# A change to a kernel

A Trainium2 kernel in raw Bass. Each change is traced through the code before it is run; then its result is given, and at the end why.

## The inputs

From the reference program:

~~~python
D_MODEL = 1024
BATCH = 1
SEQ = 512
DEPTH = 1
DEC_BATCH = 1
DEC_SEQ = 256
PAST_LEN = 128
HEAD_DIM = 64
A_Q_HEADS = 8
A_KV_HEADS = 2
A_GROUP = A_Q_HEADS // A_KV_HEADS
B_WINDOWS = (128, 512, 2048)
B_DILATIONS = (1, 4, 16)
B_N_GROUPS = len(B_WINDOWS)
B_HEADS_PER_GROUP = 4
B_HEADS = B_N_GROUPS * B_HEADS_PER_GROUP
D_FF = 4 * D_MODEL
GRID_W = 64
AXIAL_THETA = 10000.0
PARTIAL_THETA = 500000.0
PARTIAL_ROPE_DIM = HEAD_DIM // 4
Q_BLOCK = 128
EPS = 1e-6
A_Q_W = A_Q_HEADS * HEAD_DIM
A_KV_W = A_KV_HEADS * HEAD_DIM
B_W = B_HEADS * HEAD_DIM
B_OUT_W = B_HEADS_PER_GROUP * HEAD_DIM
IN_SPLITS = (A_Q_W, A_KV_W, A_KV_W, B_W, B_W, B_W, D_MODEL, D_MODEL)
IN_W = sum(IN_SPLITS)
kernel_name = "hybrid_axial_gqa_dilated_encoder"
_drawn_inputs = setup_inputs
def setup_inputs(seed: int = 0) -> dict:
    key = jax.random.key(seed)
    ks = jax.random.split(key, 13)
    f32 = jnp.float32
    def w(k, shape, fan_in):
        return jax.random.normal(k, shape, f32) * (fan_in ** -0.5)
    def gain(k, shape):
        return 1.0 + 0.02 * jax.random.normal(k, shape, f32)
    return {
        "x_prompt": jax.random.normal(ks[0], (BATCH, SEQ, D_MODEL), f32),
        "x_sample": jax.random.normal(ks[1], (DEC_BATCH, DEC_SEQ, D_MODEL), f32),
        "w_in": w(ks[2], (DEPTH, D_MODEL, IN_W), D_MODEL),
        "w_a_out": w(ks[3], (DEPTH, A_Q_W, D_MODEL), A_Q_W),
        "w_b_out": w(ks[4], (DEPTH, B_OUT_W, D_MODEL), B_OUT_W),
        "w_out": w(ks[5], (DEPTH, D_MODEL, D_MODEL), D_MODEL),
        "g_mix": gain(ks[6], (DEPTH, D_MODEL)),
        "q_gain": gain(ks[7], (DEPTH, HEAD_DIM)),
        "k_gain": gain(ks[8], (DEPTH, HEAD_DIM)),
        "g_mlp": gain(ks[9], (DEPTH, D_MODEL)),
        "w_up": w(ks[10], (DEPTH, D_MODEL, D_FF), D_MODEL),
        "w_down": w(ks[11], (DEPTH, D_FF, D_MODEL), D_FF),
        "g_final": gain(ks[12], (D_MODEL,)),
    }
def setup_inputs(seed=0):
    import zlib
    import numpy as np
    out = dict(_drawn_inputs(seed))
    spreads = {}
    factors = {'g_mix': 8.0, 'q_gain': 8.0, 'k_gain': 8.0, 'g_mlp': 9.121, 'g_final': 8.251}
    for name, (base, spread) in spreads.items():
        noise = np.random.default_rng([zlib.crc32(name.encode()), seed]).standard_normal(out[name].shape)
        drawn = base * np.exp(spread * noise) if base else spread * noise
        out[name] = __import__('jax').numpy.asarray(drawn.astype(out[name].dtype))
    for name, factor in factors.items():
        out[name] = (out[name] * factor).astype(out[name].dtype)
    return out
~~~

## The kernel

This version passes the check below. Parts that the changes do not touch are left out, as marked.

~~~python
from contextlib import ExitStack
import numpy as np
import concourse.bass as bass
from concourse import mybir
F32 = mybir.dt.float32
F32R = mybir.dt.float32r
ALU = mybir.AluOpType
ACT = mybir.ActivationFunctionType
AX_X = mybir.AxisListType.X
P = 128
D = 1024
KC = D // P
TILES, PROMPT_TILES = 6, 4
TOK = TILES * P
PROMPT, SAMPLE = 512, 256
HALF = TOK // 2
HD = 64
A_HEADS, A_KV, A_GROUP = 8, 2, 4
B_HEADS, B_GROUPS = 4, 3
FF = 4096
COLS = 512
EPS = 1e-6
SCALE = HD ** -0.5
RING = 16
MLP_STEPS = FF // COLS
# ... lines 26 to 31 stand in the diff
STAT_B = TILES * B_HEADS
STATS = STAT_A + B_GROUPS * STAT_B
def weight_blocks():
    def full(name, matrix, col, rows):
        return (name, [[(matrix, k * P, col, COLS, 0, 0, P)] for k in range(rows // P)])
    def head_pairs(name, matrix, col):
        return (name, [[(matrix, (x * A_GROUP + g) * HD, col, COLS, 0, x * HD, HD) for x in range(A_KV)]
                       for g in range(A_GROUP)])
# ... lines 40 to 46 stand in the diff
    gate_b = [full(f"gb{j}", "w_in", G_B + j * COLS, D) for j in range(2)]
# ... lines 48 to 53 left out
    branch_a, band, classes = [], [], []
# ... lines 55 to 69 left out
def make_schedule():
    blocks = weight_blocks()
    sizes = {name: len(chunks) for name, chunks in blocks}
    owner = [name for name, chunks in blocks for _ in chunks]
    branch_a, band, classes = attention_units()
    steps, units, finished, turned, fresh = [], [], set(), set(), []
    state = {"cut": 0, "tick": 0}
# ... lines 77 to 82 left out
    def unit(name, i, count, rate=0, cut=2, between=None):
        need = len(owner) - owner[::-1].index(name)
        cuts(max(0, need - state["cut"]))
        assert state["cut"] >= need
        for j in range(rate - 1):
            steps.append(("part", name, i, sizes[name] * j // rate, sizes[name] * (j + 1) // rate))
            (between or attend)()
        steps.append(("unit", name, i))
        cuts(cut)
        if i == count - 1:
            finished.add(name)
# ... lines 94 to 100 stand in the diff
            return classes.pop(0)
# ... lines 102 to 112 left out
    def attend(count=1):
        for _ in range(count):
# ... lines 115 to 134 left out
            if 0 <= i - 2 < len(units):
# ... lines 136 to 143 stand in the diff
    waiting = []
    def turn_next():
        b, t = waiting.pop(0)
        steps.append(("turn_qk", b, t))
        fresh.append([(b, t), 0])
    def rotated_unit(name, t, rate=0):
        unit(name, t, TILES, rate)
        waiting.append((name, t))
        while len(waiting) > 2:
            turn_next()
# ... lines 154 to 183 stand in the diff
                unit(name, t, TILES, rate)
                if waiting:
# ... lines 186 to 239 left out
class Plan:
    def __init__(self):
        self.blocks, self.units, self.steps = make_schedule()
        self.chunks = [c for _, chunks in self.blocks for c in chunks]
        self.start, self.index, self.size = {}, {}, {}
        n = 0
        for b, (name, chunks) in enumerate(self.blocks):
            self.start[name], self.index[name], self.size[name] = n, b, len(chunks)
            n += len(chunks)
# ... lines 249 to 258 stand in the diff
                self.turn_no[s] = len(self.turn_no)
# ... lines 260 to 263 left out
        self.landed, self.landed_total = [], [0] * RING
# ... lines 265 to 269 left out
    for u, (branch, _, _) in enumerate(units):
# ... lines 271 to 275 left out
def build(nc, x_prompt, x_sample, w_in, w_a_out, w_b_out, w_out, g_mix, q_gain, k_gain, g_mlp, w_up,
          w_down, g_final, rope_a_tab, rope_b_tab, mask_tab, ident_tab, x_turned, g_turned, y_prompt, y_sample):
    plan = Plan()
    blocks, units, steps = plan.blocks, plan.units, plan.steps
    matrices = {"w_in": w_in[0], "w_a_out": w_a_out[0], "w_b_out": w_b_out[0], "w_out": w_out[0]}
# ... lines 281 to 287 left out
    with ExitStack() as ctx:
        def sb(stack, name, shape, dt=F32):
            return stack.enter_context(nc.sbuf_tensor(name, shape, dt))
        def sem(name):
            return ctx.enter_context(nc.semaphore(name))
        st = ExitStack()
        ring_whole = sb(st, "ring_whole", [P, RING, COLS])
# ... lines 295 to 299 left out
        ident = sb(ctx, "ident", [P, P])
        band_mask = sb(ctx, "band_mask", [P, 3 * P])
        class_mask = sb(ctx, "class_mask", [P, 3, 8])
        rope_qc = sb(ctx, "rope_qc", [P, PROMPT_TILES, HD])
        rope_qs = sb(ctx, "rope_qs", [P, PROMPT_TILES, HD])
        rope_kc = sb(ctx, "rope_kc", [P, PROMPT_TILES, HD])
        rope_ks = sb(ctx, "rope_ks", [P, PROMPT_TILES, HD])
        rope_b = sb(ctx, "rope_b", [P, 10, 2, 16])
# ... lines 308 to 312 left out
        x_eps = sb(ctx, "x_eps", [P, TILES])
        x_rms = sb(ctx, "x_rms", [P, TILES])
        x_rms_c = sb(ctx, "x_rms_c", [P, TILES])
        x_rms_row = sb(ctx, "x_rms_row", [P, TOK])
# ... lines 317 to 326 stand in the diff
        xT = sb(st, "xT", [P, KC, TOK])
        st.close()
        st = ExitStack()
        q_tok = sb(st, "q_tok", [P, TILES, A_HEADS * HD])
        k_hi = sb(st, "k_hi", [P, TOK], F32R)
# ... lines 332 to 341 stand in the diff
        st.close()
        st = ExitStack()
        sb(st, "hold_r", [P, 24576 // 4])
        rope_raw = sb(st, "rope_raw", [P, 2, PROMPT_TILES, HD])
# ... lines 346 to 353 stand in the diff
        o_b = sb(st, "o_b", [P, B_GROUPS, TILES, GW])
        st.close()
        st = ExitStack()
        sb(st, "hold_o", [P, (21504 + 12288) // 4])
        oTa_hi = sb(st, "oTa_hi", [P, 4, TOK], F32R)
# ... lines 359 to 365 stand in the diff
# ... lines 366 to 371 left out
        st = ExitStack()
# ... lines 373 to 392 left out
        def banks(name):
            return [ctx.enter_context(nc.psum_tensor(f"{name}{i}", [P, 512], F32)) for i in range(2)]
        unit_ps, score_ps, turn_ps, out_ps = banks("unit_ps"), banks("score_ps"), banks("turn_ps"), banks("out_ps")
        landed = [sem(f"landed{i}") for i in range(RING)]
        x_landed = [sem(f"x_landed{i}") for i in range(TILES)]
        ident_in = sem("ident_in")
# ... lines 399 to 405 left out
# ... lines 406 to 413 stand in the diff
# ... lines 414 to 419 left out
        unit_done = sem("unit_done")
        unit_free = [sem(f"unit_free{i}") for i in range(2)]
# ... lines 422 to 434 stand in the diff
# ... lines 435 to 464 left out
        def free_of(sems, n):
            return sems[n % 2], n // 2 + 1
# ... lines 467 to 469 left out
        def tokens_of(name, t):
            if name in ("v12", "qk1", "qk2"):
                return slice(t, PROMPT, 4) if t < PROMPT_TILES else slice(PROMPT + t - 4, TOK, 2)
# ... lines 473 to 479 stand in the diff
        def class_order(branch, t):
            return (int(branch) - 1) * TILES + t
# ... lines 482 to 488 stand in the diff
# ... lines 489 to 493 left out
        def _(sp):
# ... lines 495 to 501 stand in the diff
                        sp.dma_start(ring_whole[part:part + rows, n % RING, at:at + width],
                                     matrices[matrix][row:row + rows, col:col + width]).then_inc(landed[n % RING], 16)
# ... lines 504 to 562 left out
        def _(pe):
# ... lines 564 to 570 left out
            def unit(name, i, end):
                n = plan.unit_no[("unit", name, i)]
                begin = begun.get(n, 0)
                begun[n] = end
                if begin == 0:
                    wait_bank(pe, unit_free, n)
# ... lines 577 to 584 stand in the diff
                    for c in range(2):
                        pe.wait_ge(*free_of(turn_free, plan.turn_no[("turn_b", 1, c)]))
                for k in range(begin, end):
                    if i == 0:
                        pe.wait_ge(lo_cut, first_chunk + k + 1)
                    if name == "wo0" and i == 0:
                        pe.wait_ge(*((mix_ready_0, k + 1) if k < 4 else (mix_ready_1, k - 3)))
                    slot = (first_chunk + k) % RING
                    if token_major:
                        cols = tokens_of(name, i)
                        last = split_product(out[:, :], (act_hi[:, k, cols], act_lo[:, k, cols]), ring(slot),
                                             k == 0, k == size - 1)
                    else:
                        c, h = i // 2, i % 2
                        hi, lo = {"g": (act_hi, act_lo), "a": (oTa_hi, oTa_lo),
                                  "b": (oTb_hi, oTb_lo)}[name[0] if name[0] == "g" else name[1]]
                        cols = slice(h * HALF, (h + 1) * HALF)
# ... lines 602 to 608 stand in the diff
                    if p == 2:
                        pe.wait_ge(lo_cut, k + 1)
                    for t in range(TILES):
                        if p < 2 and t % 3 == 0:
                            pe.wait_ge((x_hi, x_lo)[p], 2 * k + t // 3 + 1)
# ... lines 614 to 627 stand in the diff
                for tt in {seg[1] + seg[2] - 1 for seg in segs}:
                    pe.wait_ge(*free_of(turn_free, plan.turn_no[("turn_qk", "kva", tt)]))
# ... lines 630 to 662 left out
            def turn_p(u):
# ... lines 664 to 669 left out
# ... lines 670 to 676 stand in the diff
                if branch == "A" and u % 2 == 0:
                    return
                pe.wait_ge(*free_of(turn_free, plan.turn_no[("turn_p", u)]))
                bank = out_ps[group[u] % 2]
# ... lines 681 to 726 left out
            for s in steps:
                kind = s[0]
                if kind == "unit":
# ... lines 730 to 740 stand in the diff
                                            ident[:, :])
# ... lines 742 to 749 stand in the diff
                        last = pe.matmul(turn_ps[n % 2][:, c * P:(c + 1) * P], x_rms[:, t:t + 1].broadcast_to([P, P]),
                                         ident[:, :], start=True, stop=True)
                    last.then_inc(turned, 1)
                elif kind == "turn2":
# ... lines 754 to 759 left out
                    last.then_inc(turned, 1)
                elif kind == "turn_qk":
# ... lines 762 to 768 stand in the diff
                                            tok[:, plan.qk_no[s] % TOK_BUFS, c * P:(c + 1) * P], ident[:, :])
                    last.then_inc(turned, 1)
# ... lines 771 to 801 left out
# ... lines 802 to 808 stand in the diff
            def cut_hi(slot):
                act.activation(ring_hi[:, slot, :], ring_whole[:, slot, :], ACT.Copy).then_inc(hi_cut, 1)
# ... lines 811 to 817 left out
            def norm(x_ap, junk, n):
                act.activation(junk, x_ap, ACT.Square, accum_out=ssq[:, n % 2:n % 2 + 1]).then_inc(squares, 1)
# ... lines 820 to 857 stand in the diff
                    act.activation(v_b[:, i, GW:], bank[:, :], ACT.Copy, scale=x_rms_c[:, i:i + 1]).then_inc(unit_free[n % 2], 1)
                elif name[0] == "g":
                    c, h = i // 2, i % 2
                    part = gate[:, c, h * HALF:(h + 1) * HALF]
                    act.wait_ge(*free_of(unit_free, n))
                    act.activation(part, part, ACT.Tanh, scale=0.5).then_inc(gate_ready, 1)
            for s in steps:
# ... lines 865 to 876 left out
                elif kind == "norm":
                    t = s[1]
                    act.wait_ge(x_landed[t], 16)
                    act.activation(x_in[:, t, :], x_in[:, t, :], ACT.Square,
# ... lines 881 to 889 stand in the diff
                elif kind == "turn_r":
                    n, j = plan.turn_no[s], s[1]
                    first, width = (0, PROMPT) if j == 0 else (PROMPT, SAMPLE)
# ... lines 893 to 926 left out
                elif kind == "turn_q":
                    n, t = plan.turn_no[s], s[1]
                    act.wait_ge(turned, n + 1)
                    if t >= 2:
# ... lines 931 to 947 stand in the diff
# ... lines 948 to 1024 left out
        def _(dve):
            chain = [0]
            def link(ins):
                chain[0] += 1
                ins.then_inc(dve_step, 1)
                dve.wait_ge(dve_step, chain[0])
# ... lines 1031 to 1037 left out
                return dve.tensor_tensor(lo, src, hi.bitcast(F32), ALU.subtract)
# ... lines 1039 to 1089 stand in the diff
                                         heads, ALU.mult, ALU.add).then_inc(q_sums, 1)
                dve.wait_ge(q_roots, 1)
                link(dve.reciprocal(q_scale[:, :], q_scale[:, :]))
            def scale_gate(name, i):
# ... lines 1094 to 1100 left out
                dve.tensor_tensor(gate[:, c, cols], unit_ps[n % 2][:, 0:HALF], x_rms_row[:, cols],
                                  ALU.mult).then_inc(unit_free[n % 2], 1)
            def rotate_b(name, t):
# ... lines 1104 to 1121 stand in the diff
                dve.wait_ge(relu_done, i * 8 + v + 1)
# ... lines 1123 to 1134 left out
            def maxima(u):
# ... lines 1136 to 1140 left out
                bank = score_ps[u % 2][:, 0:ns * width]
                if branch == "A":
                    link(dve.tensor_reduce(cols, bank.rearrange("p (s w) -> p s w", s=ns), AX_X, ALU.max))
# ... lines 1144 to 1152 stand in the diff
                    mask = band_mask[:, first:first + width]
                    mask = mask.unsqueeze(1).broadcast_to(shape)
                    view = "p (s w) -> p s w"
                    split = dict(s=ns)
# ... lines 1157 to 1167 left out
            def normalise(u):
                branch, t, segs = units[u]
                ns, width = len(segs), segs[0][2] * P
                col = stat_col(branch, t, segs[0][0])
# ... lines 1172 to 1178 stand in the diff
                branch, t, segs = units[u]
                ns, h = len(segs), segs[0][0]
                col = stat_col(branch, t, h)
# ... lines 1182 to 1197 left out
            for s in steps:
# ... lines 1199 to 1207 left out
                elif kind == "roots":
                    dve.wait_ge(x_squares, TILES)
                    link(dve.tensor_scalar(x_ms[:, :], x_ssq[:, :], 1.0 / D, EPS, ALU.mult, ALU.add))
# ... lines 1211 to 1229 stand in the diff
                    t = s[1]
# ... lines 1231 to 1252 left out
                elif kind == "turn2":
                    n, t, half = plan.turn_no[s], s[1], s[2]
                    dve.wait_ge(turn_hi, plan.split_no[s] + 1)
                    at = (slice(None), slice(4 * half, 4 * half + 4), slice(t * P, (t + 1) * P))
                    last = lo_of_turn(act_hi[at], act_lo[at],
                                      turn_ps[n % 2][:, :].rearrange("p (c t) -> p c t", c=4))
                    last.then_inc(turn_free[n % 2], 1)
# ... lines 1260 to 1267 stand in the diff
                        dve.wait_ge(tables_in, 48)
# ... lines 1269 to 1291 left out
                elif kind == "turn_qk" and s[1] == "kva":
                    n, t = plan.turn_no[s], s[2]
                    dve.wait_ge(keys_hi, t + 1)
                    cols = slice(t * P, (t + 1) * P)
# ... lines 1296 to 1302 stand in the diff
                elif kind == "send_stats":
# ... lines 1304 to 1372 left out
    pos = np.arange(PROMPT)
    row, col = rope_angles(pos // 64, HD // 2, 10000.0), rope_angles(pos % 64, HD // 2, 10000.0)
    cos = np.concatenate([np.cos(row), np.cos(row), np.cos(col), np.cos(col)], 1)
    sin = np.concatenate([-np.sin(row), np.sin(row), -np.sin(col), np.sin(col)], 1)
    a = np.stack([cos, sin]).reshape(2, PROMPT_TILES, P, HD).transpose(2, 0, 1, 3)
    rows = np.arange(P)
# ... lines 1379 to 1395 left out
def kernel(**inputs):
# ... lines 1397 to 1401 left out
    rows = np.concatenate([np.asarray(inputs["x_prompt"])[0], np.asarray(inputs["x_sample"])[0]])
    tables["x_turned"] = rows.T.reshape(KC, P, TOK)
    tables["g_turned"] = np.asarray(inputs["g_mix"])[0].reshape(KC, P).T
    for name in _INS + _TABLES + _TURNED:
        a = np.ascontiguousarray(inputs[name] if name in inputs else tables[name])
        arrays[f"in_{name}"] = a
        args.append(nc.dram_tensor(f"in_{name}", a.shape, mybir.dt.from_np(a.dtype), kind="ExternalInput").ap())
    for name, n in (("y_prompt", PROMPT), ("y_sample", SAMPLE)):
        args.append(nc.dram_tensor(name, (1, n, D), F32, kind="ExternalOutput").ap())
# ... lines 1411 to 1413 left out
~~~

## The check

Each version is built for the chip and then run in the instruction-level simulator with its race detector on. The run must end, and the outputs must be finite and agree with the reference within bounds. A version can fail by a data race, a semaphore race, a deadlock, NaN or inf, wrong values, a read of memory that it has not written, or a refusal by the build. The simulator fills memory that was never written with NaN and refuses most reads of bytes that still belong to an earlier tile. The race detector takes semaphore waits and drains, with what follows from them, as order. Queue order serves between TensorE's matmuls and transposes, except in the row-tile case below; on another engine it does not order a compute instruction's write after an earlier compute instruction's read, whatever the distance. It also counts as data races, when nothing orders them, two engines on one PSUM bank and 32-partition quadrant, reads included; two matmuls from different row tiles of one tiling mode into one bank and quadrant; and two Pool instructions in which different Q7 cores both read or both write the same 16 partitions, the cores being counted from each operand's start partition. A wait on an engine's compute instruction covers its earlier compute instructions. Most reads of SBUF or PSUM bytes last written under another tensor's name are refused, padding included.

## Change 1, to the kernel above

~~~diff
--- before.py
+++ after.py
@@ -26,6 +26,7 @@
 NEG = -1.0e30
 TOK_BUFS = 2
 PT_BUFS = 3
+P_BUFS = 4
 Q_A, K_A, V_A, Q_B, K_B, V_B, G_A, G_B = 0, 512, 640, 768, 1536, 2304, 3072, 4096
 GW = B_HEADS * HD
 STAT_A = TILES * A_HEADS
@@ -40,7 +41,7 @@
     def paired(name, cols):
         return (name, [[("w_in", k * P, c, COLS // len(cols), j * (COLS // len(cols)), 0, P)
                         for j, c in enumerate(cols)] for k in range(KC)])
-    blocks = [full("qa", "w_in", Q_A, D), paired("kva", [K_A, V_B]), paired("qk0", [Q_B, K_B]),
+    blocks = [paired("kva", [K_A, V_B]), full("qa", "w_in", Q_A, D), paired("qk0", [Q_B, K_B]),
               full("v12", "w_in", V_B + GW, D), paired("qk1", [Q_B + GW, K_B + GW]),
               paired("qk2", [Q_B + 2 * GW, K_B + 2 * GW])]
     gate_a = [full(f"ga{j}", "w_in", G_A + j * COLS, D) for j in range(2)]
@@ -94,7 +95,7 @@
     def next_unit():
         if branch_a:
             last_keys = branch_a[0][2][0][1] + branch_a[0][2][0][2] - 1
-            return branch_a.pop(0) if ("kva", last_keys) in turned else None
+            return branch_a.pop(0) if ("kva", last_keys) in turned and "scaled" in state else None
         if len(units) % 2:
             return (classes if units[-1][0] in "12" else band).pop(0)
         if classes and ("qk" + classes[0][0], classes[0][1] + 1) in turned:
@@ -136,8 +137,8 @@
                 steps.append(("turn_p", i - 2))
             if paired and not early:
                 steps.append(("scores_pair", i))
-            if i < len(units):
-                steps.append(("scores", i))
+            if paired:
+                steps.extend([("softmax", i), ("softmax", i + 1)])
             if 0 <= i - 3 < len(units):
                 steps.append(("pv", i - 3))
             state["tick"] += 1
@@ -154,30 +155,33 @@
     for k in range(KC):
         steps.append(("x_turned", k, 0))
         cuts(1)
-        steps += [("x_turned", k, 1), ("qa_pass", k)]
-    finished.add("qa")
+        steps += [("x_turned", k, 1), ("kva_pass", k)]
+    finished.add("kva")
     steps.append(("tables",))
     for j in range(KC):
         cuts(1)
         if j < TILES:
             steps.append(("norm", j))
     steps.append(("roots",))
-    def take_qa(t):
-        steps.append(("take_qa", t))
-    take_qa(0)
-    take_qa(1)
-    for t in range(TILES):
-        unit("kva", t, TILES, 3)
-        if t == 1:
-            steps += [("turn_r", 0), ("turn_r", 1)]
-        waiting.append(("kva", t))
-        if t + 2 < TILES:
-            take_qa(t + 2)
-            if t + 2 == TILES - 1:
-                steps.append(("scale_q",))
-        while len(waiting) > 1:
+    keys_left = list(range(TILES))
+    def take_keys():
+        if keys_left:
+            t = keys_left.pop(0)
+            steps.append(("take_kva", t))
+            waiting.append(("kva", t))
+        if len(waiting) > 2 or (waiting and not keys_left):
             turn_next()
         attend(1)
+    take_keys()
+    take_keys()
+    for t in range(TILES):
+        unit("qa", t, TILES, 3, between=take_keys)
+        if t == 3:
+            steps += [("turn_r", 0), ("turn_r", 1)]
+        take_keys()
+    assert not waiting
+    steps.append(("scale_q",))
+    state["scaled"] = True
     for name, rate in (("qk0", 3), ("v12", 3), ("qk1", 3), ("qk2", 3)):
         for t in range(TILES):
             if name == "v12":
@@ -249,10 +253,7 @@
         self.owner = [b for b, (_, chunks) in enumerate(self.blocks) for _ in chunks]
         self.unit_no, self.turn_no, self.qk_no = {}, {}, {}
         self.split_no = {}
-        self.square_no = {}
         for s in self.steps:
-            if s[0] == "take_qa" or s[:2] == ("unit", "kva"):
-                self.square_no[s] = len(self.square_no)
             if s[0] == "unit":
                 self.unit_no[s] = len(self.unit_no)
             elif s[0] in ("turn_qk", "turn_q", "turn_r", "turn_p", "turn_b", "turn2"):
@@ -317,10 +318,9 @@
         g_col = sb(ctx, "g_col", [P, KC])
         ssq = sb(ctx, "ssq", [P, 2])
         rms = sb(ctx, "rms", [P, 2])
-        k_ssq = sb(ctx, "k_ssq", [P, A_KV])
-        k_rms = sb(ctx, "k_rms", [P, A_KV])
+        k_ssq = sb(ctx, "k_ssq", [P, TILES * A_KV])
+        k_rms = sb(ctx, "k_rms", [P, TILES * A_KV])
         q_scale = sb(ctx, "q_scale", [P, STAT_A])
-        qk_sq = sb(ctx, "qk_sq", [P, 512])
         q_hi = sb(ctx, "q_hi", [P, 2, A_GROUP, P], F32R)
         q_lo = sb(ctx, "q_lo", [P, 2, A_GROUP, P], F32R)
         st = ExitStack()
@@ -332,10 +332,10 @@
         k_lo = sb(st, "k_lo", [P, TOK], F32R)
         v_a = sb(st, "v_a", [P, TILES, A_KV * HD])
         oT_a = sb(st, "oT_a", [P, 4, TOK])
-        probs = sb(st, "probs", [P, 2, 512])
+        probs = sb(st, "probs", [P, P_BUFS, 512])
         probsT = sb(st, "probsT", [P, PT_BUFS, 512])
         tok = sb(st, "tok", [P, TOK_BUFS, 512])
-        rot = sb(st, "rot", [P, 512])
+        rot = sb(st, "rot", [P, P])
         qkT_c = sb(st, "qkT_c", [P, 4, 512])
         v_b = sb(st, "v_b", [P, TILES, B_GROUPS * GW])
         qkT_0 = sb(st, "qkT_0", [P, 4, TOK])
@@ -346,8 +346,11 @@
         qk_gain = sb(st, "qk_gain", [P, 2, HD])
         st.close()
         st = ExitStack()
-        sb(st, "hold_n", [P, (41984 + (TOK_BUFS + PT_BUFS - 2) * 2048 + 2048) // 4])
+        sb(st, "hold_n", [P, (41984 + (TOK_BUFS + PT_BUFS + P_BUFS - 4) * 2048 + 512) // 4])
         rot_q = sb(st, "rot_q", [P, 512])
+        q_sq = sb(st, "q_sq", [P, 512])
+        k_sq = sb(st, "k_sq", [P, TILES, P])
+        sb(st, "hold_s", [P, 1024 // 4])
         x_in = sb(st, "x_in", [P, TILES, D])
         st.close()
         st = ExitStack()
@@ -359,7 +362,7 @@
         oTa_lo = sb(st, "oTa_lo", [P, 4, TOK], F32R)
         oTb_hi = sb(st, "oTb_hi", [P, 2, TOK], F32R)
         oTb_lo = sb(st, "oTb_lo", [P, 2, TOK], F32R)
-        sb(st, "hold_g", [P, 4096 // 4 + (TOK_BUFS + PT_BUFS - 4) * 512])
+        sb(st, "hold_g", [P, 2560 // 4 + (TOK_BUFS + PT_BUFS + P_BUFS - 6) * 512])
         gate = sb(st, "gate", [P, 4, TOK])
         st.close()
         st = ExitStack()
@@ -406,8 +409,6 @@
         x_sqrt = sem("x_sqrt")
         x_roots = sem("x_roots")
         rms_spread = sem("rms_spread")
-        qa_done = sem("qa_done")
-        qa_free = sem("qa_free")
         gate_ready = sem("gate_ready")
         q_sums = sem("q_sums")
         rope_in = sem("rope_in")
@@ -422,13 +423,17 @@
         turned = sem("turned")
         turn_hi = sem("turn_hi")
         turn_free = [sem(f"turn_free{i}") for i in range(2)]
-        qk_squares = sem("qk_squares")
+        q_squares = sem("q_squares")
+        k_squared = sem("k_squared")
+        k_sums = sem("k_sums")
+        kva_done = sem("kva_done")
+        kva_copied = sem("kva_copied")
+        kva_free = sem("kva_free")
+        qk_copied = sem("qk_copied")
         q_roots = sem("q_roots")
         k_roots = sem("k_roots")
-        tok_ready = sem("tok_ready")
         keys_hi = sem("keys_hi")
         qa_squared = sem("qa_squared")
-        q_ready = sem("q_ready")
         scored = sem("scored")
         maxed = sem("maxed")
         expd = sem("expd")
@@ -473,7 +478,7 @@
             return slice(t * P, (t + 1) * P)
         def block_end(b):
             name = blocks[b][0]
-            if name == "qa":
+            if name == "kva":
                 return 0
             return plan.unit_no[("unit", name, 7 if name[0] in "gy" else TILES - 1)] + 1
         last_of_tile = {units[u][1]: u for u in range(len(units)) if units[u][0] == "A"}
@@ -482,7 +487,16 @@
         def class_buffer(branch, t):
             return class_order(branch, t) % 4
         band_end = max(u for u, unit in enumerate(units) if unit[0] == "0") + 1
-        qa_banks = unit_ps + score_ps + out_ps
+        kva_banks = turn_ps + score_ps + out_ps
+        def rotated(name, t):
+            if name == "kva":
+                return kva_free, t + 1
+            return free_of(unit_free, plan.unit_no[("unit", name, t)])
+        rotations = [("kva", t) for t in range(TILES)] + [(b, t) for b in ("qk0", "qk1", "qk2") for t in range(TILES)]
+        assert [s[1:] for s in plan.qk_no] == rotations
+        def wait_tok(eng, q):
+            if q >= TOK_BUFS:
+                eng.wait_ge(turned, plan.turn_no[("turn_qk",) + rotations[q - TOK_BUFS]] + 1)
         def piece(k, half):
             return slice(None), k, slice(half * HALF, (half + 1) * HALF)
         def gate_no(name, i):
@@ -495,7 +509,7 @@
             def load_chunks(ns):
                 for n in ns:
                     if RING <= n < RING + KC:
-                        sp.wait_ge(qa_done, TILES)
+                        sp.wait_ge(kva_done, TILES)
                     elif n >= RING:
                         sp.wait_ge(unit_done, block_end(plan.owner[n - RING]))
                     for matrix, row, col, width, at, part, rows in plan.chunks[n]:
@@ -577,8 +591,6 @@
                 out = unit_ps[n % 2]
                 first_chunk, size = plan.start[name], plan.size[name]
                 token_major = name[:2] not in ("ga", "gb", "ya", "yb")
-                if name == "kva" and i < 2 and begin == 0:
-                    pe.wait_ge(qa_free, i + 1)
                 if name == "ya0" and i == 0:
                     pe.wait_ge(oa_ready, 4)
                 if name == "yb0" and i == 0:
@@ -602,7 +614,7 @@
                         last = split_product(out[:, 0:HALF], ring(slot, slice(c * P, (c + 1) * P)),
                                              (hi[:, k, cols], lo[:, k, cols]), k == 0, k == size - 1)
                 return last
-            def qa_pass(k):
+            def kva_pass(k):
                 for p in range(3):
                     if p == 0:
                         pe.wait_ge(hi_cut, k + 1)
@@ -614,14 +626,14 @@
                         tokens = slice(t * P, (t + 1) * P)
                         sta = (act_lo if p == 1 else act_hi)[:, k, tokens]
                         mov = (ring_lo if p == 2 else ring_hi)[:, k, :]
-                        last = pe.matmul(qa_banks[t][:, :], sta, mov, start=(k == 0 and p == 0),
+                        last = pe.matmul(kva_banks[t][:, :], sta, mov, start=(k == 0 and p == 0),
                                          stop=(k == KC - 1 and p == 2))
                         if k == KC - 1 and p == 2:
-                            last.then_inc(qa_done, 1)
+                            last.then_inc(kva_done, 1)
             def scores_a(u):
                 _, t, segs = units[u]
                 if u == 0:
-                    pe.wait_ge(qa_free, TILES)
+                    pe.wait_ge(kva_free, TILES)
                 else:
                     pe.wait_ge(expd, u)
                 pe.wait_ge(*free_of(turn_free, plan.turn_no[("turn_q", t)]))
@@ -670,7 +682,7 @@
                 wait_bank(pe, turn_free, n)
                 for b in range(width):
                     last = pe.transpose(turn_ps[n % 2][:, b * P:(b + 1) * P],
-                                        probs[:, u % 2, b * P:(b + 1) * P], ident[:, :])
+                                        probs[:, u % P_BUFS, b * P:(b + 1) * P], ident[:, :])
                 last.then_inc(turned, 1)
             def pv(u):
                 branch, t, segs = units[u]
@@ -730,11 +742,11 @@
                     unit(s[1], s[2], plan.size[s[1]]).then_inc(unit_done, 1)
                 elif kind == "part":
                     unit(s[1], s[2], s[4])
-                elif kind == "qa_pass":
-                    qa_pass(s[1])
+                elif kind == "kva_pass":
+                    kva_pass(s[1])
                 elif kind == "turn_q":
                     n, t = plan.turn_no[s], s[1]
-                    pe.wait_ge(q_ready, t + 1)
+                    pe.wait_ge(*free_of(unit_free, plan.unit_no[("unit", "qa", t)]))
                     wait_bank(pe, turn_free, n)
                     for c in range(A_GROUP):
                         last = pe.transpose(turn_ps[n % 2][:, c * P:(c + 1) * P], q_tok[:, t, c * P:(c + 1) * P],
@@ -742,8 +754,6 @@
                     last.then_inc(turned, 1)
                 elif kind == "turn_r":
                     n, j = plan.turn_no[s], s[1]
-                    if n == 0:
-                        pe.wait_ge(ident_in, 16)
                     pe.wait_ge(x_roots, 1)
                     wait_bank(pe, turn_free, n)
                     for c, t in enumerate(range(4) if j == 0 else range(4, TILES)):
@@ -762,7 +772,9 @@
                     n = plan.turn_no[s]
                     if n == 0:
                         pe.wait_ge(ident_in, 16)
-                    pe.wait_ge(tok_ready, plan.qk_no[s] + 1)
+                    if n < 2:
+                        pe.wait_ge(kva_free, 2)
+                    pe.wait_ge(*rotated(s[1], s[2]))
                     wait_bank(pe, turn_free, n)
                     for c in range(1 if s[1] == "kva" else 4):
                         last = pe.transpose(turn_ps[n % 2][:, c * P:(c + 1) * P],
@@ -802,7 +814,9 @@
         @block.scalar
         def _(act):
             act.dma_start(g_col[:, :], g_turned).then_inc(gain_in, 16)
-            act.dma_start(ring_whole[:, 0, :], matrices["w_in"][0:P, Q_A:Q_A + COLS]).then_inc(landed[0], 16)
+            for matrix, row, col, width, at, part, rows in plan.chunks[0]:
+                act.dma_start(ring_whole[part:part + rows, 0, at:at + width],
+                              matrices[matrix][row:row + rows, col:col + width]).then_inc(landed[0], 16)
             act.wait_ge(dve_step, 1)
             class_at = [u for u, (branch, _, _) in enumerate(units) if branch in "12"]
             act.activation(rms[:, 0:1], eps[:, :], ACT.Sqrt)
@@ -820,38 +834,30 @@
                 act.wait_ge(squares, n + 1)
                 act.activation(rms[:, n % 2:n % 2 + 1], ssq[:, n % 2:n % 2 + 1], ACT.Sqrt, scale=1.0 / D,
                                bias=eps[:, :]).then_inc(roots, 1)
-            def tok_buffer(q):
-                if q >= TOK_BUFS:
-                    before = next(x for x, m in plan.qk_no.items() if m == q - TOK_BUFS)
-                    act.wait_ge(turned, plan.turn_no[before] + 1)
-                return tok[:, q % TOK_BUFS, :]
-            def take_qa(t):
-                act.wait_ge(qa_done, t + 1)
-                act.wait_ge(qk_squares, plan.square_no[("take_qa", t)])
-                act.activation(qk_sq[:, :], qa_banks[t][:, :], ACT.Square).then_inc(qa_squared, 1)
+            def take_kva(t):
+                bank = kva_banks[t]
+                act.wait_ge(x_roots, 1)
+                act.activation(v_a[:, t, :], bank[:, P:2 * P], ACT.Copy, scale=x_rms[:, t:t + 1])
+                act.activation(v_b[:, t, 0:GW], bank[:, 2 * P:], ACT.Copy,
+                               scale=x_rms[:, t:t + 1]).then_inc(kva_copied, 1)
             def take_unit(name, i):
                 n = plan.unit_no[("unit", name, i)]
                 bank = unit_ps[n % 2]
-                if name in ("kva", "qk0", "qk1", "qk2"):
+                if name == "qa":
+                    act.wait_ge(unit_done, n + 1)
+                    if i:
+                        act.wait_ge(q_squares, i)
+                    act.activation(q_sq[:, :], bank[:, :], ACT.Square).then_inc(qa_squared, 1)
+                elif name in ("qk0", "qk1", "qk2"):
                     q = plan.qk_no[("turn_qk", name, i)]
                     act.wait_ge(unit_done, n + 1)
-                    buf = tok_buffer(q)
-                    if name == "kva":
-                        act.wait_ge(x_roots, 1)
-                        act.wait_ge(qk_squares, plan.square_no[("unit", "kva", i)])
-                        act.activation(qk_sq[:, 0:P], bank[:, 0:P], ACT.Square)
-                        act.activation(v_a[:, i, :], bank[:, P:2 * P], ACT.Copy, scale=x_rms[:, i:i + 1])
-                        act.activation(v_b[:, i, 0:GW], bank[:, 2 * P:], ACT.Copy, scale=x_rms[:, i:i + 1])
-                        act.activation(buf[:, 0:P], bank[:, 0:P], ACT.Copy).then_inc(unit_free[n % 2], 1)
-                    else:
-                        if name != "qk0":
-                            act.wait_ge(rms_spread, 2)
-                        scale = (x_rms if name == "qk0" else x_rms_c)[:, i:i + 1]
-                        act.activation(buf, bank[:, :], ACT.Copy, scale=scale).then_inc(unit_free[n % 2], 1)
-                    if name == "kva":
-                        act.wait_ge(qk_squares, plan.square_no[("unit", "kva", i)] + 1)
-                        act.activation(k_rms[:, :], k_ssq[:, :], ACT.Sqrt, scale=1.0 / HD,
-                                       bias=x_eps[:, i:i + 1]).then_inc(k_roots, 1)
+                    wait_tok(act, q)
+                    if name != "qk0":
+                        act.wait_ge(rms_spread, 2)
+                    scale = (x_rms if name == "qk0" else x_rms_c)[:, i:i + 1]
+                    act.activation(tok[:, q % TOK_BUFS, :].rearrange("p (h d) -> p h d", d=HD)[:, :, 16:],
+                                   bank[:, :].rearrange("p (h d) -> p h d", d=HD)[:, :, 16:], ACT.Copy,
+                                   scale=scale).then_inc(qk_copied, 1)
                 elif name == "v12":
                     act.wait_ge(unit_done, n + 1)
                     act.wait_ge(rms_spread, 2)
@@ -881,9 +887,14 @@
                                    accum_out=x_ssq[:, t:t + 1]).then_inc(x_squares, 1)
                 elif kind == "roots":
                     act.wait_ge(x_means, 1)
+                    for t in range(TILES):
+                        act.wait_ge(kva_done, t + 1)
+                        act.activation(k_sq[:, t, :], kva_banks[t][:, 0:P], ACT.Square).then_inc(k_squared, 1)
                     act.activation(x_rms[:, :], x_ms[:, :], ACT.Sqrt).then_inc(x_sqrt, 1)
-                elif kind == "take_qa":
-                    take_qa(s[1])
+                    act.wait_ge(k_sums, 1)
+                    act.activation(k_rms[:, :], k_ssq[:, :], ACT.Sqrt, scale=1.0 / HD).then_inc(k_roots, 1)
+                elif kind == "take_kva":
+                    take_kva(s[1])
                 elif kind == "scale_q":
                     act.wait_ge(q_sums, 1)
                     act.activation(q_scale[:, :], q_scale[:, :], ACT.Sqrt).then_inc(q_roots, 1)
@@ -931,17 +942,17 @@
                         act.wait_ge(scored, last_of_tile[t - 2] + 1)
                     act.activation(q_hi[:, t % 2, :, :], turn_ps[n % 2][:, :].rearrange("p (h t) -> p h t", h=A_GROUP),
                                    ACT.Copy).then_inc(turn_hi, 1)
-                elif kind == "scores":
+                elif kind == "softmax":
                     u = s[1]
                     branch, t, segs = units[u]
                     act.wait_ge(maxed, u + 1)
-                    if branch == "A" and u >= 2:
-                        act.wait_ge(turned, plan.turn_no[("turn_p", u - 2)] + 1)
-                    src = score_ps[u % 2] if branch == "A" else probs[:, u % 2, :]
+                    if branch == "A" and u >= P_BUFS:
+                        act.wait_ge(turned, plan.turn_no[("turn_p", u - P_BUFS)] + 1)
+                    src = score_ps[u % 2] if branch == "A" else probs[:, u % P_BUFS, :]
                     at = 0
                     for j, (h, k0, nk) in enumerate(segs):
                         col = stat_col(branch, tile_of(units[u], segs[j]), h)
-                        last = act.activation(probs[:, u % 2, at:at + nk * P], src[:, at:at + nk * P], ACT.Exp,
+                        last = act.activation(probs[:, u % P_BUFS, at:at + nk * P], src[:, at:at + nk * P], ACT.Exp,
                                               bias=neg_max[:, col:col + 1],
                                               scale=q_scale[:, col:col + 1] if branch == "A" else 1.0,
                                               accum_out=den[:, col:col + 1])
@@ -1039,51 +1050,58 @@
             def lo_of_half(hi, lo, src):
                 return dve.scalar_tensor_tensor(lo, src, 0.5, hi.bitcast(F32), ALU.mult, ALU.subtract)
             def rotate_q(t):
-                bank, buf = qa_banks[t], q_tok[:, t, :]
+                n = plan.unit_no[("unit", "qa", t)]
+                bank = unit_ps[n % 2]
                 pos = t % PROMPT_TILES
                 dve.wait_ge(qa_squared, t + 1)
                 dve.tensor_reduce(q_scale[:, t * A_HEADS:(t + 1) * A_HEADS],
-                                  qk_sq[:, :].rearrange("p (h d) -> p h d", d=HD), AX_X, ALU.add).then_inc(qk_squares, 1)
+                                  q_sq[:, :].rearrange("p (h d) -> p h d", d=HD), AX_X, ALU.add).then_inc(q_squares, 1)
                 if t:
-                    dve.wait_ge(q_ready, t)
+                    dve.wait_ge(*rotated("qa", t - 1))
                 pairs = bank[:, :].rearrange("p (h a x e) -> p h a x e", h=A_HEADS, a=2, x=2)
                 turned_pairs = rot_q[:, :].rearrange("p (h a x e) -> p h a x e", h=A_HEADS, a=2, x=2)
                 sines = rope_qs[:, pos, :].rearrange("p (a x e) -> p a x e", a=2, x=2)
                 for x in range(2):
-                    dve.tensor_tensor(turned_pairs[:, :, :, x, :], pairs[:, :, :, 1 - x, :],
-                                      sines[:, :, x, :].unsqueeze(1).broadcast_to([P, A_HEADS, 2, 16]), ALU.mult)
-                heads = dict(k=A_KV, g=A_GROUP)
-                buf = buf.rearrange("p (g k d) -> p k g d", **heads)
-                dve.tensor_tensor(buf, bank[:, :].rearrange("p (k g d) -> p k g d", **heads),
-                                  rope_qc[:, pos, :].unsqueeze(1).unsqueeze(1).broadcast_to([P, A_KV, A_GROUP, HD]),
-                                  ALU.mult).then_inc(qa_free, 1)
-                dve.wait_ge(qa_free, t + 1)
-                dve.tensor_tensor(buf, buf, rot_q[:, :].rearrange("p (k g d) -> p k g d", **heads),
-                                  ALU.add).then_inc(q_ready, 1)
+                    last = dve.tensor_tensor(turned_pairs[:, :, :, x, :], pairs[:, :, :, 1 - x, :],
+                                             sines[:, :, x, :].unsqueeze(1).broadcast_to([P, A_HEADS, 2, 16]), ALU.mult)
+                link(last)
+                heads = bank[:, :].rearrange("p (h d) -> p h d", d=HD)
+                link(dve.tensor_tensor(heads, heads, rope_qc[:, pos, :].unsqueeze(1).broadcast_to([P, A_HEADS, HD]),
+                                       ALU.mult))
+                split = dict(k=A_KV, g=A_GROUP)
+                dve.tensor_tensor(q_tok[:, t, :].rearrange("p (g k d) -> p k g d", **split),
+                                  bank[:, :].rearrange("p (k g d) -> p k g d", **split),
+                                  rot_q[:, :].rearrange("p (k g d) -> p k g d", **split),
+                                  ALU.add).then_inc(unit_free[n % 2], 1)
             def rotate_k(t):
                 q = plan.qk_no[("turn_qk", "kva", t)]
-                n = plan.unit_no[("unit", "kva", t)]
-                nh, width = A_KV, A_KV * HD
-                buf = tok[:, q % TOK_BUFS, 0:width]
+                bank = kva_banks[t]
                 pos = t % PROMPT_TILES
-                dve.wait_ge(*free_of(unit_free, n))
-                if q:
-                    dve.wait_ge(tok_ready, q)
-                dve.tensor_reduce(k_ssq[:, :], qk_sq[:, 0:width].rearrange("p (h d) -> p h d", d=HD), AX_X,
-                                  ALU.add).then_inc(qk_squares, 1)
-                heads = buf.rearrange("p (h d) -> p h d", d=HD)
-                dve.wait_ge(k_roots, t + 1)
-                link(dve.reciprocal(k_rms[:, :], k_rms[:, :]))
-                link(dve.tensor_tensor(heads, heads, k_rms[:, :].unsqueeze(2).broadcast_to([P, nh, HD]), ALU.mult))
-                pairs = buf.rearrange("p (h a x e) -> p h a x e", h=nh, a=2, x=2)
-                turned_pairs = rot[:, 0:width].rearrange("p (h a x e) -> p h a x e", h=nh, a=2, x=2)
+                heads = bank[:, 0:P].rearrange("p (h d) -> p h d", d=HD)
+                dve.wait_ge(kva_copied, t + 1)
+                link(dve.tensor_tensor(heads, heads, k_rms[:, t * A_KV:(t + 1) * A_KV].unsqueeze(2)
+                                       .broadcast_to([P, A_KV, HD]), ALU.mult))
+                if t:
+                    dve.wait_ge(*rotated("kva", t - 1))
+                pairs = bank[:, 0:P].rearrange("p (h a x e) -> p h a x e", h=A_KV, a=2, x=2)
+                turned_pairs = rot[:, 0:P].rearrange("p (h a x e) -> p h a x e", h=A_KV, a=2, x=2)
                 sines = rope_ks[:, pos, :].rearrange("p (a x e) -> p a x e", a=2, x=2)
                 for x in range(2):
                     last = dve.tensor_tensor(turned_pairs[:, :, :, x, :], pairs[:, :, :, 1 - x, :],
-                                             sines[:, :, x, :].unsqueeze(1).broadcast_to([P, nh, 2, 16]), ALU.mult)
+                                             sines[:, :, x, :].unsqueeze(1).broadcast_to([P, A_KV, 2, 16]), ALU.mult)
                 link(last)
-                link(dve.tensor_tensor(heads, heads, rope_kc[:, pos, :].unsqueeze(1).broadcast_to([P, nh, HD]), ALU.mult))
-                dve.tensor_tensor(buf, buf, rot[:, 0:width], ALU.add).then_inc(tok_ready, 1)
+                link(dve.tensor_tensor(heads, heads, rope_kc[:, pos, :].unsqueeze(1).broadcast_to([P, A_KV, HD]),
+                                       ALU.mult))
+                wait_tok(dve, q)
+                dve.tensor_tensor(tok[:, q % TOK_BUFS, 0:P], bank[:, 0:P], rot[:, 0:P], ALU.add).then_inc(kva_free, 1)
+            def key_norms():
+                dve.wait_ge(k_squared, TILES)
+                link(dve.tensor_reduce(k_ssq[:, :], k_sq[:, :, :].rearrange("p t (h d) -> p (t h) d", d=HD), AX_X, ALU.add))
+                sums = k_ssq[:, :].rearrange("p (t h) -> p t h", h=A_KV)
+                dve.scalar_tensor_tensor(sums, x_eps[:, :].unsqueeze(2).broadcast_to([P, TILES, A_KV]), float(HD), sums,
+                                         ALU.mult, ALU.add).then_inc(k_sums, 1)
+                dve.wait_ge(k_roots, 1)
+                link(dve.reciprocal(k_rms[:, :], k_rms[:, :]))
             def scale_queries():
                 heads = q_scale[:, :].rearrange("p (t h) -> p t h", h=A_HEADS)
                 dve.scalar_tensor_tensor(heads, x_eps[:, :].unsqueeze(2).broadcast_to([P, TILES, A_HEADS]), float(HD),
@@ -1104,18 +1122,21 @@
                 q = plan.qk_no[("turn_qk", name, t)]
                 n = plan.unit_no[("unit", name, t)]
                 row = t % PROMPT_TILES if name == "qk0" else 4 + t
-                front = tok[:, q % TOK_BUFS, :].rearrange("p (h d) -> p h d", d=HD)[:, :, 0:16]
+                rms = (x_rms if name == "qk0" else x_rms_c)[:, t:t + 1]
+                front = unit_ps[n % 2][:, :].rearrange("p (h d) -> p h d", d=HD)[:, :, 0:16]
                 other = rot[:, 0:P].rearrange("p (h d) -> p h d", d=16)
                 cos = rope_b[:, row, 0, :].unsqueeze(1).broadcast_to([P, 8, 16])
-                dve.wait_ge(*free_of(unit_free, n))
-                dve.wait_ge(tok_ready, q)
+                dve.wait_ge(qk_copied, q - TILES + 1)
+                dve.wait_ge(*rotated(*rotations[q - 1]))
                 for x in range(2):
-                    last = dve.tensor_tensor(other[:, :, 8 * x:8 * x + 8], front[:, :, 8 - 8 * x:16 - 8 * x],
-                                             rope_b[:, row, 1, 8 * x:8 * x + 8].unsqueeze(1)
-                                             .broadcast_to([P, 8, 8]), ALU.mult)
+                    last = dve.scalar_tensor_tensor(other[:, :, 8 * x:8 * x + 8], front[:, :, 8 - 8 * x:16 - 8 * x], rms,
+                                                    rope_b[:, row, 1, 8 * x:8 * x + 8].unsqueeze(1)
+                                                    .broadcast_to([P, 8, 8]), ALU.mult, ALU.mult)
                 link(last)
-                link(dve.tensor_tensor(front, front, cos, ALU.mult))
-                dve.tensor_tensor(front, front, other, ALU.add).then_inc(tok_ready, 1)
+                link(dve.scalar_tensor_tensor(front, front, rms, cos, ALU.mult, ALU.mult))
+                wait_tok(dve, q)
+                dve.tensor_tensor(tok[:, q % TOK_BUFS, :].rearrange("p (h d) -> p h d", d=HD)[:, :, 0:16], front, other,
+                                  ALU.add).then_inc(unit_free[n % 2], 1)
             def square_up(i, v):
                 h, c = v // 4, v % 4
                 cols = slice(h * HALF, (h + 1) * HALF)
@@ -1144,9 +1165,9 @@
                     dve.scalar_tensor_tensor(cols, cols, -1.0, q_scale[:, col:col + ns], ALU.mult,
                                              ALU.mult).then_inc(maxed, 1)
                     return
-                if u >= 2:
-                    dve.wait_ge(turned, plan.turn_no[("turn_p", u - 2)] + 1)
-                dst = probs[:, u % 2, 0:ns * width]
+                if u >= P_BUFS:
+                    dve.wait_ge(turned, plan.turn_no[("turn_p", u - P_BUFS)] + 1)
+                dst = probs[:, u % P_BUFS, 0:ns * width]
                 if branch == "0":
                     first = (segs[0][1] - t + 1) * P
                     shape = [P, ns, width]
@@ -1172,7 +1193,7 @@
                 dve.wait_ge(expd, u + 1)
                 link(dve.reciprocal(den[:, col:col + ns], den[:, col:col + ns]))
                 for s in range(ns):
-                    part = probs[:, u % 2, s * width:(s + 1) * width]
+                    part = probs[:, u % P_BUFS, s * width:(s + 1) * width]
                     last = dve.tensor_scalar(part, part, den[:, col + s:col + s + 1], None, ALU.mult)
                 last.then_inc(probs_scaled, 1)
             def take_out(u):
@@ -1211,19 +1232,20 @@
                     dve.tensor_scalar(x_eps[:, :], x_ms[:, :], EPS, None, ALU.mult).then_inc(x_means, 1)
                     dve.wait_ge(x_sqrt, 1)
                     dve.reciprocal(x_rms[:, :], x_rms[:, :]).then_inc(x_roots, 1)
+                    key_norms()
                 elif kind == "turn_r" and s[1] == 1:
                     dve.wait_ge(*free_of(turn_free, plan.turn_no[("turn_r", 0)]))
                     dve.wait_ge(*free_of(turn_free, plan.turn_no[s]))
-                    dve.wait_ge(tok_ready, plan.qk_no[("turn_qk", "kva", 1)] + 1)
+                    dve.wait_ge(*rotated("qa", 3))
                     for j, (first, r) in enumerate(((0, 4), (PROMPT, 2))):
                         row = x_rms_row[:, first:first + r * P].rearrange("p (a r) -> p r a", r=r)
-                        picked = rot[:, 0:r * P].rearrange("p (r a) -> p r a", r=r)
+                        picked = rot_q[:, 0:r * P].rearrange("p (r a) -> p r a", r=r)
                         link(dve.tensor_tensor(picked, row, ident[:, :].unsqueeze(1).broadcast_to([P, r, P]), ALU.mult))
                         dve.tensor_reduce(x_rms_c[:, first // P:first // P + r], picked, AX_X,
                                           ALU.add).then_inc(rms_spread, 1)
                         dve.wait_ge(rms_spread, j + 1)
-                elif kind == "take_qa":
-                    rotate_q(s[1])
+                elif kind == "take_kva":
+                    rotate_k(s[1])
                 elif kind == "scale_q":
                     scale_queries()
                 elif kind == "norm2":
@@ -1260,8 +1282,8 @@
                 elif kind == "unit":
                     name, i = s[1], s[2]
                     n = plan.unit_no[s]
-                    if name == "kva":
-                        rotate_k(i)
+                    if name == "qa":
+                        rotate_q(i)
                     elif name[0] == "g":
                         scale_gate(name, i)
                     elif name in ("qk0", "qk1", "qk2"):
@@ -1296,7 +1318,7 @@
                     lo_of_turn(k_hi[:, cols], k_lo[:, cols], turn_ps[n % 2][:, 0:P]).then_inc(turn_free[n % 2], 1)
                 elif kind == "divide":
                     normalise(s[1])
-                elif kind == "scores":
+                elif kind == "softmax":
                     maxima(s[1])
                 elif kind == "pv":
                     take_out(s[1])
~~~

### Trace

1. Hunks in order.
- `P_BUFS = 4`; blocks now kva, qa; `next_unit` also needs `"scaled"`.
- `attend` emits `softmax` i, i+1 when `paired`.
- Schedule: `kva_pass`, `take_keys`, qa as ordinary units, `turn_r` after qa 3; `square_no` removed.
- Buffers: `k_ssq`/`k_rms` [P,12], `qk_sq` removed, `probs` 4 deep, `rot` [P,128], new `q_sq`, `k_sq`, `hold_s`; `hold_n`, `hold_g` resized.
- Semaphores renamed or added; `kva_banks = turn_ps + score_ps + out_ps`; `rotated`, `wait_tok`.
- SP waits `kva_done`; PE: `kva_pass`, `scores_a` on `kva_free`, `turn_q` on `unit_free`, `turn_qk` on `kva_free`; chunk 0 loaded in two parts.
- ACT: `take_kva`, qa square, partial qk copy, key squares in `roots`, `softmax`.
- DVE: `rotate_q`, `rotate_k`, `rotate_b` in place in PSUM, `key_norms`, `rot_q` in `turn_r`.

2. Schedule with rate 3: two `take_keys` per unit inside, one after. Steps: take 0, take 1; part qa0, take 2, turn k0; part, take 3, turn k1; unit qa0; take 4, turn k2; part qa1, take 5, turn k3 (waiting 3,4,5); then turns k4, k5 since `keys_left` is empty. `waiting` is empty at the assert. Turn numbers 0..5 are kva 0..5, so `n == 0` still waits `ident_in`, ahead of `turn_r`. `qk_no` order matches `rotations` for kva.

3. `tok` reuse. `rotate_k(2)` does `wait_tok(dve, 2)`: `turned >= 1`. PE turn k0 needs `kva_free >= 2`, given by `rotate_k(0)`, `rotate_k(1)`, both earlier on DVE. PE first runs part qa0, needing `lo_cut` for chunks that are cut before its parts. Take 3 waits turn k1, which needs `kva_free >= 2` and has n=1, no earlier turn in its bank. Take 4 waits turn k2; PE needs `kva_free >= 3` and `turn_free[0]` from DVE's k0 step, which precedes take 4. Take 5 likewise. No cycle forms.

4. PSUM aliasing. Banks 0,1 are `turn_ps`: transposes n<2 wait `kva_free >= 2`, and `rotate_k` waited `kva_copied`, so ACT's copies are covered. Banks 2..5: `scores_a(0)` waits `kva_free >= 6`, and `pv` follows on PE. Band or class scores cannot come first, because `next_unit` returns a branch A unit or None while `branch_a` holds units. In `rotate_k(t)` DVE touches bank t after `kva_copied >= t+1`, which covers the `roots` squares too; ACT moves to bank t+1.

5. Layout in bytes. `q_tok` 12288, `k_hi`, `k_lo`, `v_a` 3072 each give 21504; `oT_a` 12288 gives 33792; `probs` 8192 gives 41984; `probsT` 6144 gives 48128; `tok` 4096 gives 52224; `rot` 512 gives 52736. `hold_n` = 41984 + 5·2048 + 512 = 52736. `rot_q`, `q_sq`, `k_sq`, `hold_s` = 2048+2048+3072+1024 = 8192 = `qkT_c`, so `x_in` starts at `v_b` (60928), as before (50176+2048 = 52224 was the old `v_b`... old `qkT_c` began at 50176, so `v_b` at 58368 and `x_in` at 52224). Corrected: `x_in` now starts at `v_b` and spans `v_b` (18432) plus part of `qkT_0`. ACT's `v_b` write waits `x_roots`, which follows `x_squares >= TILES`, so the norms are done. `gate` offset: 33792 + 18432 + 2560 + 6144 = 60928; old 33792+18432+4096+2048 = 58368; both equal `v_b`. Net growth is +4096 −1536 −2048 +80 = 592 bytes; the total cannot be formed from the printed lines.

6. `qkT_c` over `rot_q`, `q_sq`, `k_sq`. Its first write follows a qk1 turn, which waits `rotated`, a DVE instruction later than every `rotate_q` and `turn_r` read; the writer lines are left out. `q_sq`: ACT waits `q_squares >= i` before overwriting, DVE waits `qa_squared`. `k_sq` is written before `k_squared >= 6`.

7. `rot_q` in `turn_r`. DVE waits `rotated("qa", 3)` before overwriting; after each reduce it waits `rms_spread`, so `rotate_q(4)`'s writes are ordered. `rot`: `rotate_k(t)` waits `kva_free >= t`; the first `rotate_b` (q=6) waits `rotated("kva", 5)`; later ones wait the previous unit's `unit_free`.

8. `roots`. ACT writes `k_sq`, `x_rms`, waits `k_sums`. DVE reads `x_eps` in `key_norms` after `x_sqrt`, which follows `x_means`, and `k_squared`. `k_ssq` link precedes the update. sqrt((ssq + 64·x_eps)/64) equals the old sqrt(ssq/64 + x_eps). The reciprocal is linked before `rotate_k` reads `k_rms`. In `scale_queries`, the last `q_scale` reduce is covered by later links in `rotate_q(5)`.

9. Tables. `rotate_k(0)` now comes first and reads `rope_ks`, `rope_kc`. Earlier `rotate_q(0)` read `rope_qs` with no wait of its own, after `roots`. The writers are in lines left out; the links in `roots` and `key_norms` cover earlier DVE writes.

10. `unit_free` counts. Each qa and qk unit gets exactly one increment, now from DVE; v12 keeps ACT's. For qk units ACT copies columns 16: then `qk_copied`; DVE waits `q - TILES + 1` (1 for q=6, 18 for q=23) before touching the bank. PE's turn waits `unit_free`, which follows both writers of `tok`. ACT reads `x_rms` for qk0 after the `x_roots` wait in `take_kva`. DVE reads `x_rms_c` after its own `rms_spread` waits. Could `wait_tok(act, 6)` block? It needs turn k4, long issued. q=8 needs turn qk0 0; its placement depends on loop lines left out, and ACT had the same wait at the same step earlier.

11. Operands. Each new DVE instruction has at most one PSUM tensor input, such as `bank` with `rot`, `front` with `other`, `pairs` with `sines`; writes to PSUM are fp32. The Trainium skill's page "PSUM — Partial Sum Buffer" allows one PSUM tensor input and 4-byte writes. `scalar_tensor_tensor` operands are partition plus two free dims. The next matmul group starts with `start=True`, so DVE writes to a bank leave no stale sum.

12. `landed[0]`. Two DMAs add 32; `landed_total` is formed in lines left out, from `plan.chunks`, where chunk 0 now has two parts. Slot 0's reuse (chunk 16) waits `kva_done >= 6`. Chunks 24..31 wait `unit_done >= 6`, qa units being 0..5; `block_end("kva")` is unreachable beyond the first branch.

13. `softmax` pairs. Units i, i+1 use `score_ps` 0 and 1, `probs` slots i%4, (i+1)%4. Reuse waits `turn_p(u-4)`: at tick i=4, `turn_p` 0 and 1 came at ticks 2 and 3. The old wait would have needed `turn_p(i-1)`, not yet issued; four buffers remove that. `scores_a(u)` waiting `expd >= u` covers the previous pair's Exp reads. The DVE mask write into `probs` slot u after `turned` also follows the normalise that fed that transpose. `scores_pair`, `paired` and `early` are left out.

14. Weighing. No printed line shows an unordered access, a cycle or an illegal operand. The riskiest new access is the transpose into `turn_ps` while it still serves as `kva_banks[0..1]`, closed by `pe.wait_ge(kva_free, 2)`. Remaining doubt lies in the omitted pairing lines, the rope writers and SBUF room. The forecast is a pass.

Verdict before the run: it passes the check (chance of passing: 66 in 100).

### Result

The version passed the check. It also gave the right result on a Trainium2 chip.

## Why change 1 passed

A near version failed with a data race:

~~~text
PsumBankConflict: PSUM bank conflict (core 0): DVE READ(unit_ps0) and the earlier Activation READ(unit_ps0) both use PSUM bank 0, partitions 0-31, and nothing orders them: the earlier instruction is Activation instruction #89 and engine DVE is only synchronized with Activation instructions through #87.
Prior Instruction I-5627 : ACT Activation wait:S[turned]>=5 out=[dt.float32@tok_set+16:[[1024, 128], [64, 8], [1, 48]]] in=[dt.float32@unit_ps0_set+16:[[512, 128], [64, 8], [1, 48]], 0, dt.float32@x_rms_set:[[6, 128], [1, 1]], 0] func=ActivationFunctionType.Copy  update:S[qk_copied]++1
[cut]
~~~

From that version to this one:

~~~diff
--- before.py
+++ after.py
@@ -1127,5 +1127,5 @@
                 other = rot[:, 0:P].rearrange("p (h d) -> p h d", d=16)
                 cos = rope_b[:, row, 0, :].unsqueeze(1).broadcast_to([P, 8, 16])
-                dve.wait_ge(unit_done, n + 1)
+                dve.wait_ge(qk_copied, q - TILES + 1)
                 dve.wait_ge(*rotated(*rotations[q - 1]))
                 for x in range(2):
@@ -1136,5 +1136,4 @@
                 link(dve.scalar_tensor_tensor(front, front, rms, cos, ALU.mult, ALU.mult))
                 wait_tok(dve, q)
-                dve.wait_ge(qk_copied, q - TILES + 1)
                 dve.tensor_tensor(tok[:, q % TOK_BUFS, :].rearrange("p (h d) -> p h d", d=HD)[:, :, 0:16], front, other,
                                   ALU.add).then_inc(unit_free[n % 2], 1)
~~~

The change splits the evacuation of each qk unit between two engines on one bank. ACT copies columns `16:` of every head from `unit_ps[n % 2]` and increments `qk_copied`. DVE reads and rewrites columns `0:16` of the same bank in `rotate_b`. The columns are disjoint, but the check counts two engines on one bank and quadrant as a race, reads included. The Trainium skill's page "PSUM — Partial Sum Buffer" states the same for the chip, disjoint columns included; message and page agree.

The line that holds it is `dve.wait_ge(qk_copied, q - TILES + 1)`, placed before DVE's first read of `front`: 1 for q=6, 18 for q=23.

The near version waited there only on `dve.wait_ge(unit_done, n + 1)`, which orders DVE after the matmuls, and kept the `qk_copied` wait for the last add. Its message names ACT's copy I-5627 (`unit_ps0_set+16`, 8 heads of 48 columns, scale `x_rms`, `wait:S[turned]>=5`, which is `wait_tok` for q=6, qk0 tile 0, unit 6, bank 0) against a DVE read, likely the first `scalar_tensor_tensor` on `front`. In the earlier kernel `rotate_b` worked on `tok` in SBUF and never touched the bank. The near version on a chip: not run.

The trace in hindsight. Step 10 decided it, naming the `qk_copied` wait "before touching the bank"; step 14 ranked the `turn_ps` alias higher.

Step 5: 33792+4096+6144+4096+2048 put old `rot`'s end, and so the start of old `qkT_c`, at 50176, as the step says, but the opening claim that `x_in` sat at `v_b` "as before" is false: old `x_in` began at 52224, old `v_b` at 58368, as the step then corrects. Its "net growth" of 592 adds overlaid and persistent space; the overlay grows 2560 bytes, the persistent tiles shrink 1968. The step's `gate` offset is false: `oTa_hi`, `oTa_lo`, `oTb_hi` and `oTb_lo` take 36864 bytes, not 18432, so `gate` starts at 79360 (76800 before), which is the end of `v_b` and the start of `qkT_0`, not `v_b`; the alignment is still kept.

Steps 6, 9, 10, 12 and 13 rested partly on left-out lines. The pass settles SBUF room, the rope writers, `landed_total` and the pairing for this run.

To carry over. When a change makes ScalarE and VectorE share the evacuation of one PSUM bank, check that the second engine waits on the first engine's semaphore before its first access to the bank, not only on the matmul's, even for reads of disjoint columns.
